# Differential attention: softmax normalisation and the two-map combination moved from before the value product to after it

A Trainium2 kernel in Tile, reviewed for correctness before it was run.

## The reference

~~~python
import math
import jax
import jax.numpy as jnp
from jax import lax
import numpy as np
D_MODEL = 1024
BATCH = 1
SEQ = 1024
DEPTH = 2
CTX_LEN = 256
GRID_W = 64
BLOCK = 128
WINDOW = 128
ROPE_BASE = 10000.0
NORM_EPS = 1e-6
NEG_INF = -1e30
F32 = jnp.float32
MIX_W = D_MODEL
RW_HEAD = 64
RW_W = MIX_W // 4
RW_HEADS = RW_W // RW_HEAD
RW_DECAY_LORA = 32
RW_ICLR_LORA = 32
RW_GATE_LORA = 64
RW_GN_EPS = 64e-5
DF_W = MIX_W // 4
DF_HEADS = 4
DF_V = DF_W // DF_HEADS
DF_QK = DF_V // 2
GQ_W = MIX_W - RW_W - DF_W
GQ_HEAD = 64
GQ_HEADS = GQ_W // GQ_HEAD
GQ_KV = 2
GQ_GROUP = GQ_HEADS // GQ_KV
D_FF = ((8 * D_MODEL // 3 + 127) // 128) * 128
IN_SIZES = (RW_W, RW_W, RW_W, RW_GATE_LORA, 2 * RW_DECAY_LORA, 2 * RW_ICLR_LORA,
            DF_HEADS * 2 * DF_QK, DF_HEADS * 2 * DF_QK, DF_W,
            GQ_HEADS * GQ_HEAD, GQ_KV * GQ_HEAD, GQ_KV * GQ_HEAD)
IN_W = sum(IN_SIZES)
kernel_name = 'hybrid_rwkv7_diffattn_swa_prefix_dit'
def rms_norm(x, g):
    xf = x.astype(F32)
    y = xf * lax.rsqrt(jnp.mean(xf * xf, axis=-1, keepdims=True) + NORM_EPS)
    return (y * g.astype(F32)).astype(x.dtype)
def dwconv3(x, w):
    xp = jnp.pad(x, ((0, 0), (1, 1), (0, 0)))
    return xp[:, :-2] * w[0] + xp[:, 1:-1] * w[1] + xp[:, 2:] * w[2]
def split_cols(p):
    cuts, off = [], 0
    for n in IN_SIZES[:-1]:
        off += n
        cuts.append(off)
    return jnp.split(p, cuts, axis=-1)
def axial_rope_tables(rows, dim):
    row = jnp.repeat(jnp.arange(rows, dtype=F32), GRID_W)
    col = jnp.tile(jnp.arange(GRID_W, dtype=F32), rows)
    n_freq = dim // 4
    inv = ROPE_BASE ** (-jnp.arange(n_freq, dtype=F32) / n_freq)
    ang = jnp.stack([row, col], axis=-1)[:, :, None] * inv
    return jnp.cos(ang), jnp.sin(ang)
def apply_axial_rope(x, cos, sin):
    shp = x.shape
    xs = x.astype(F32).reshape(shp[:3] + (2, 2, shp[-1] // 4))
    x1, x2 = xs[..., 0, :], xs[..., 1, :]
    cs, sn = cos[None, :, None], sin[None, :, None]
    out = jnp.stack([x1 * cs - x2 * sn, x2 * cs + x1 * sn], axis=-2)
    return out.reshape(shp).astype(x.dtype)
def rwkv_features(r, k, v, wd, ad, conv_w, w0, w_up, a0, a_up, k_k, k_a):
    B, T, _ = r.shape
    r, k, v = jnp.split(dwconv3(jnp.concatenate([r, k, v], axis=-1), conv_w).astype(F32), 3, axis=-1)
    wl = w0 + jnp.einsum('btdr,drc->btdc', jnp.tanh(wd.reshape(B, T, 2, RW_DECAY_LORA)), w_up)
    decay = jnp.exp(-jnp.exp(-jax.nn.softplus(-wl.astype(F32)) - 0.5))
    a = jax.nn.sigmoid((a0 + jnp.einsum('btdr,drc->btdc', ad.reshape(B, T, 2, RW_ICLR_LORA), a_up)).astype(F32))
    kk = (k * k_k).reshape(B, T, RW_HEADS, RW_HEAD)
    kk = kk / jnp.maximum(jnp.linalg.norm(kk, axis=-1, keepdims=True), 1e-12)
    kd = k[:, :, None] * (1.0 + (a - 1.0) * k_a)
    hd = lambda t: t.reshape(t.shape[:-1] + (RW_HEADS, RW_HEAD))
    return hd(r), hd(decay), hd(kd), hd(v), kk, hd(a)
def rwkv_scan(s0, decay, kd, v, kk, a, r):
    dir_tm = lambda t: jnp.stack([t[:, :, 0], t[:, ::-1, 1]], 0).transpose(2, 0, 1, 3, 4)
    both_tm = lambda t: jnp.stack([t, t[:, ::-1]], 0).transpose(2, 0, 1, 3, 4)
    emit = r is not None
    def step(state, inp):
        w_t, k_t, v_t, kk_t, a_t = inp[:5]
        sk = jnp.einsum('dbhvk,dbhk->dbhv', state, kk_t)
        state = (state * w_t[..., None, :] - sk[..., :, None] * (kk_t * a_t)[..., None, :]
                 + v_t[..., :, None] * k_t[..., None, :])
        out = jnp.einsum('dbhvk,dbhk->dbhv', state, inp[5]) if emit else None
        return state, out
    xs = (dir_tm(decay), dir_tm(kd), both_tm(v), both_tm(kk), dir_tm(a))
    if emit:
        xs = xs + (both_tm(r),)
    s_fin, o = lax.scan(step, s0, xs)
    if not emit:
        return s_fin, None
    return s_fin, (o[:, 0] + o[::-1, 1]).transpose(1, 0, 2, 3)
def rwkv_readout(o, r, kd, v, gd, g_up, r_k, ln_g, ln_b):
    B, T = o.shape[:2]
    mu = jnp.mean(o, axis=-1, keepdims=True)
    var = jnp.mean(jnp.square(o - mu), axis=-1, keepdims=True)
    o = ((o - mu) * lax.rsqrt(var + RW_GN_EPS)).reshape(B, T, RW_W) * ln_g + ln_b
    bonus = jnp.einsum('bthn,btdhn,hn->bth', r, kd, r_k.astype(F32))[..., None] * v
    g = jax.nn.sigmoid(gd) @ g_up
    return (o + bonus.reshape(B, T, RW_W)) * g
def diff_core(q, k, v, lam):
    s = jnp.einsum('bqhmd,bkhmd->bhmqk', q, k, preferred_element_type=F32) * (DF_QK ** -0.5)
    p = jax.nn.softmax(s, axis=-1)
    p = p[:, :, 0] - lam * p[:, :, 1]
    return jnp.einsum('bhqk,bkhd->bqhd', p.astype(v.dtype), v)
def diff_attention(q, k, v, qc, kc, vc, cos, sin, lam_vecs, norm_g, lam_init, emit_ctx):
    B, S, _ = q.shape
    nb = S // BLOCK
    qk_shape = lambda t: t.reshape(t.shape[:2] + (DF_HEADS, 2, DF_QK))
    v_shape = lambda t: t.reshape(t.shape[:2] + (DF_HEADS, DF_V))
    rope = lambda t: apply_axial_rope(t.reshape(B, S, DF_HEADS * 2, DF_QK), cos, sin).reshape(B, S, DF_HEADS, 2, DF_QK)
    lv = lam_vecs.astype(F32)
    lam = jnp.exp(jnp.sum(lv[0] * lv[1])) - jnp.exp(jnp.sum(lv[2] * lv[3])) + lam_init
    kc, vc = qk_shape(kc), v_shape(vc)
    k_all = jnp.concatenate([kc, rope(k)], axis=1)
    v_all = jnp.concatenate([vc, v_shape(v)], axis=1)
    q_blocks = rope(q).reshape(B, nb, BLOCK, DF_HEADS, 2, DF_QK).swapaxes(0, 1)
    o = lax.map(lambda qb: diff_core(qb, k_all, v_all, lam), q_blocks)
    o = o.swapaxes(0, 1).reshape(B, S, DF_HEADS, DF_V)
    head_out = lambda t: (rms_norm(t, norm_g) * (1.0 - lam_init)).reshape(t.shape[:2] + (DF_W,))
    oc = head_out(diff_core(qk_shape(qc), kc, vc, lam)) if emit_ctx else None
    return head_out(o), oc
def band_blocks(t, nb):
    tb = t.reshape((t.shape[0], nb, BLOCK) + t.shape[2:])
    tp = jnp.pad(tb, ((0, 0), (1, 1), (0, 0), (0, 0), (0, 0)))
    return jnp.concatenate([tp[:, :-2], tp[:, 1:-1], tp[:, 2:]], axis=2)
def window_gqa(q, k, v, qc, kc, vc, cos, sin, sink, emit_ctx):
    B, S, _ = q.shape
    C = kc.shape[1]
    nb = S // BLOCK
    scale = GQ_HEAD ** -0.5
    q = apply_axial_rope(q.reshape(B, S, GQ_HEADS, GQ_HEAD), cos, sin).reshape(B, nb, BLOCK, GQ_KV, GQ_GROUP, GQ_HEAD)
    k = apply_axial_rope(k.reshape(B, S, GQ_KV, GQ_HEAD), cos, sin)
    v = v.reshape(B, S, GQ_KV, GQ_HEAD)
    kc = kc.reshape(B, C, GQ_KV, GQ_HEAD)
    vc = vc.reshape(B, C, GQ_KV, GQ_HEAD)
    sink_l = sink.reshape(GQ_KV, GQ_GROUP)[..., None, None].astype(F32)
    kw, vw = band_blocks(k, nb), band_blocks(v, nb)
    s_loc = jnp.einsum('bnqkgd,bnskd->bnkgqs', q, kw, preferred_element_type=F32) * scale
    blk = jnp.arange(nb)[:, None, None]
    qpos = blk * BLOCK + jnp.arange(BLOCK)[None, :, None]
    kpos = (blk - 1) * BLOCK + jnp.arange(3 * BLOCK)[None, None, :]
    mask = (jnp.abs(kpos - qpos) <= WINDOW) & (kpos >= 0) & (kpos < S)
    s_loc = jnp.where(mask[None, :, None, None], s_loc, NEG_INF)
    s_ctx = jnp.einsum('bnqkgd,bckd->bnkgqc', q, kc, preferred_element_type=F32) * scale
    s_snk = jnp.broadcast_to(sink_l, s_ctx.shape[:-1] + (1,))
    p = jax.nn.softmax(jnp.concatenate([s_snk, s_ctx, s_loc], axis=-1), axis=-1).astype(v.dtype)
    o = (jnp.einsum('bnkgqc,bckd->bnqkgd', p[..., 1:1 + C], vc)
         + jnp.einsum('bnkgqs,bnskd->bnqkgd', p[..., 1 + C:], vw))
    oc = None
    if emit_ctx:
        qcs = qc.reshape(B, C, GQ_KV, GQ_GROUP, GQ_HEAD)
        sc = jnp.einsum('bqkgd,bckd->bkgqc', qcs, kc, preferred_element_type=F32) * scale
        snk = jnp.broadcast_to(sink_l, sc.shape[:-1] + (1,))
        pc = jax.nn.softmax(jnp.concatenate([snk, sc], axis=-1), axis=-1)[..., 1:].astype(vc.dtype)
        oc = jnp.einsum('bkgqc,bckd->bqkgd', pc, vc).reshape(B, C, GQ_W)
    return o.reshape(B, S, GQ_W), oc
def conv_ffn(h, w_gate, w_up, w_down, conv_w, conv_b):
    gate = dwconv3(h @ w_gate, conv_w) + conv_b
    return (jax.nn.silu(gate) * (h @ w_up)) @ w_down
def setup_inputs(seed: int = 0) -> dict:
    key = jax.random.key(seed)
    ks = iter(jax.random.split(key, 28))
    nrm = lambda shape, s: jax.random.normal(next(ks), shape, F32) * s
    L, D = DEPTH, D_MODEL
    return {
        'x': nrm((BATCH, SEQ, D), 1.0),
        'c': nrm((BATCH, D), 1.0),
        'ctx': nrm((BATCH, CTX_LEN, D), 1.0),
        'c_ctx': nrm((D,), 1.0),
        'ada_w': nrm((L, D, 6 * D), 0.5 * D ** -0.5),
        'ada_b': nrm((L, 6 * D), 0.02),
        'norm_g': 1.0 + nrm((L, 4, D), 0.05),
        'w_in': nrm((L, D, IN_W), D ** -0.5),
        'w_out': nrm((L, MIX_W, D), MIX_W ** -0.5),
        'rw_conv': nrm((L, 3, 3 * RW_W), 0.6),
        'rw_w0': -2.5 + nrm((L, 2, RW_W), 1.5),
        'rw_w_up': nrm((L, 2, RW_DECAY_LORA, RW_W), 0.5 * RW_DECAY_LORA ** -0.5),
        'rw_a0': nrm((L, 2, RW_W), 0.5),
        'rw_a_up': nrm((L, 2, RW_ICLR_LORA, RW_W), 0.5 * RW_ICLR_LORA ** -0.5),
        'rw_g_up': nrm((L, RW_GATE_LORA, RW_W), RW_GATE_LORA ** -0.5),
        'rw_k_k': 0.85 + nrm((L, RW_W), 0.05),
        'rw_k_a': 1.0 + nrm((L, RW_W), 0.05),
        'rw_r_k': nrm((L, RW_HEADS, RW_HEAD), 0.1),
        'rw_ln_g': 1.0 + nrm((L, RW_W), 0.05),
        'rw_ln_b': nrm((L, RW_W), 0.02),
        'df_lambda': nrm((L, 4, DF_QK), 0.1),
        'df_norm_g': 1.0 + nrm((L, DF_V), 0.05),
        'gq_sink': nrm((L, GQ_HEADS), 0.5),
        'ff_w_gate': nrm((L, D, D_FF), D ** -0.5),
        'ff_w_up': nrm((L, D, D_FF), D ** -0.5),
        'ff_w_down': nrm((L, D_FF, D), D_FF ** -0.5),
        'ff_conv_w': nrm((L, 3, D_FF), 0.6),
        'ff_conv_b': nrm((L, D_FF), 0.02),
    }
def reference(x, c, ctx, c_ctx, ada_w, ada_b, norm_g, w_in, w_out,
              rw_conv, rw_w0, rw_w_up, rw_a0, rw_a_up, rw_g_up, rw_k_k, rw_k_a, rw_r_k, rw_ln_g, rw_ln_b,
              df_lambda, df_norm_g, gq_sink,
              ff_w_gate, ff_w_up, ff_w_down, ff_conv_w, ff_conv_b):
    B, S, D = x.shape
    rows = S // GRID_W
    cos_df, sin_df = axial_rope_tables(rows, DF_QK)
    cos_gq, sin_gq = axial_rope_tables(rows, GQ_HEAD)
    s_zero = jnp.zeros((2, B, RW_HEADS, RW_HEAD, RW_HEAD), F32)
    xc = ctx
    for l in range(DEPTH):
        last = l == DEPTH - 1
        lam_init = 0.8 - 0.6 * math.exp(-0.3 * l)
        mod = (jax.nn.silu(c) @ ada_w[l] + ada_b[l]).reshape(B, 1, 6, D)
        mod_c = (jax.nn.silu(c_ctx) @ ada_w[l] + ada_b[l]).reshape(6, D)
        sh1, sc1, ga1, sh2, sc2, ga2 = (mod[:, :, i] for i in range(6))
        sh1c, sc1c, ga1c, sh2c, sc2c, ga2c = (mod_c[i] for i in range(6))
        h = rms_norm(x, norm_g[l, 0]) * (1.0 + sc1) + sh1
        hc = rms_norm(xc, norm_g[l, 0]) * (1.0 + sc1c) + sh1c
        p = split_cols(h @ w_in[l])
        pc = split_cols(hc @ w_in[l])
        rw_args = (rw_conv[l], rw_w0[l], rw_w_up[l], rw_a0[l], rw_a_up[l], rw_k_k[l], rw_k_a[l])
        rd_args = (rw_g_up[l], rw_r_k[l], rw_ln_g[l], rw_ln_b[l])
        r_c, dec_c, kd_c, v_c, kk_c, a_c = rwkv_features(pc[0], pc[1], pc[2], pc[4], pc[5], *rw_args)
        s_ctx, o_c = rwkv_scan(s_zero, dec_c, kd_c, v_c, kk_c, a_c, None if last else r_c)
        r_x, dec_x, kd_x, v_x, kk_x, a_x = rwkv_features(p[0], p[1], p[2], p[4], p[5], *rw_args)
        _, o_x = rwkv_scan(s_ctx, dec_x, kd_x, v_x, kk_x, a_x, r_x)
        y_a = rwkv_readout(o_x, r_x, kd_x, v_x, p[3], *rd_args)
        y_b, yc_b = diff_attention(p[6], p[7], p[8], pc[6], pc[7], pc[8], cos_df, sin_df,
                                   df_lambda[l], df_norm_g[l], lam_init, not last)
        y_c, yc_c = window_gqa(p[9], p[10], p[11], pc[9], pc[10], pc[11], cos_gq, sin_gq,
                               gq_sink[l], not last)
        y = jnp.concatenate([y_a.astype(x.dtype), y_b.astype(x.dtype), y_c.astype(x.dtype)], axis=-1) @ w_out[l]
        x = x + ga1 * rms_norm(y, norm_g[l, 1])
        h2 = rms_norm(x, norm_g[l, 2]) * (1.0 + sc2) + sh2
        x = x + ga2 * rms_norm(conv_ffn(h2, ff_w_gate[l], ff_w_up[l], ff_w_down[l], ff_conv_w[l], ff_conv_b[l]),
                               norm_g[l, 3])
        if not last:
            y_ac = rwkv_readout(o_c, r_c, kd_c, v_c, pc[3], *rd_args)
            yc = jnp.concatenate([y_ac.astype(xc.dtype), yc_b.astype(xc.dtype), yc_c.astype(xc.dtype)], axis=-1) @ w_out[l]
            xc = xc + ga1c * rms_norm(yc, norm_g[l, 1])
            h2c = rms_norm(xc, norm_g[l, 2]) * (1.0 + sc2c) + sh2c
            xc = xc + ga2c * rms_norm(conv_ffn(h2c, ff_w_gate[l], ff_w_up[l], ff_w_down[l], ff_conv_w[l], ff_conv_b[l]),
                                      norm_g[l, 3])
    return x
_first_inputs = setup_inputs
def setup_inputs(seed=0):
    import zlib
    import numpy as np
    out = dict(_first_inputs(seed))
    spreads = {}
    factors = {'rw_w_up': 4.984,
     'rw_k_k': 5.064,
     'rw_k_a': 3.167,
     'rw_ln_g': 5.649,
     'rw_ln_b': 8.0,
     'df_lambda': 3.886,
     'df_norm_g': 3.522,
     'gq_sink': 8.0,
     'ff_conv_b': 8.0}
    for name, (base, spread) in spreads.items():
        noise = np.random.default_rng([zlib.crc32(name.encode()), seed]).standard_normal(out[name].shape)
        drawn = base * np.exp(spread * noise) if base else spread * noise
        out[name] = jnp.asarray(drawn.astype(out[name].dtype))
    for name, factor in factors.items():
        out[name] = (out[name] * factor).astype(out[name].dtype)
    return out
_narrow_inputs = setup_inputs
def setup_inputs(seed=0):
    out = dict(_narrow_inputs(seed))
    wider = {'rw_k_k': 6.69, 'rw_ln_g': 4.19, 'rw_ln_b': 6.45, 'df_norm_g': 3.93, 'gq_sink': 12.0}
    for name, times in wider.items():
        mean = out[name].mean()
        out[name] = (mean + times * (out[name] - mean)).astype(out[name].dtype)
    return out
_drawn_inputs = setup_inputs
def setup_inputs(seed=0):
    import zlib
    import numpy as np
    out = dict(_drawn_inputs(seed))
    spreads = {}
    factors = {}
    for name, (base, spread) in spreads.items():
        noise = np.random.default_rng([zlib.crc32(name.encode()), seed]).standard_normal(out[name].shape)
        drawn = base * np.exp(spread * noise) if base else spread * noise
        out[name] = jnp.asarray(drawn.astype(out[name].dtype))
    for name, factor in factors.items():
        out[name] = (out[name] * factor).astype(out[name].dtype)
    return out
~~~

## The kernel before

This version passed the check below.

Parts that the change does not touch are left out, as marked.

~~~python
import itertools
import math
from contextlib import ExitStack
import numpy as np
import concourse.bass as bass
import concourse.tile as tile
from concourse import mybir
from concourse._compat import with_exitstack
F32 = mybir.dt.float32
F32R = mybir.dt.float32r
BF16 = mybir.dt.bfloat16
I32 = mybir.dt.int32
AF = mybir.ActivationFunctionType
ALU = mybir.AluOpType
AX = mybir.AxisListType
PSUM = bass.MemoryType.PSUM
DRAM = bass.MemoryType.DRAM
D = 1024
T = 1280
NT = 10
NCTX = 2
KD = 8
DFF = 2816
NF = DFF // 128
NEPS = 1e-6
GEPS = 64e-5
CDEC = -0.5 * math.exp(-0.5)
NEG = -1e30
SEGS = ((0, 256), (256, 1024))
DEPTH = 2
IB = 1
QR = 'sync'
QA = 'sync'
QN = 'sync'
QI = 'gpsimd'
SA = (6, 4)
SB = (7, 7)
LAG = 2
VT = ((), (1,3))
YB = 2
QB = 1
PKB = 12
SHARE = 1.0
AHD = (0.3, 0.3)
AHG = (0.05, 0.05)
LEAD = (2, 2)
GQL = (2, 2)
ADS = (4, 4)
HPG = (0, 0)
HPA = (0, 0)
ABF = 8
NLO = "vp"
QF = "sync"
OPX = (1, 3, 5, 7)
VHB = 1
QSB = 3
PTB = 3
GPB = 4
TL = True
BASE = ("hA0", "fB", "x", "xj", "h")
DLD = (1, 1)
OPB = 1, 3, 3
ED = "p"
EX = "v"
EY = "v"
EZ = "p"
ES = "p"
EM = "v"
E1 = "p"
E2 = "v"
E3 = "p"
E4 = "v"
HB = 2
MRB = "od"
UFB = "ds"
ODB = 1
XB = 2
RRB = 2
PCP = ()
GRAM = 2
ADB = 0
HPO = (4000, 1000)
INV = ('pvp', 'vpp')
RSP = ""
GXB = 2
GDL = (4, 4)
GHI = "v"
GLO = "p"
RT = "x", "x", "dr", "dh", "dl"
NX = 2
FA = 2
RB = 3
UB = 2
DF_HEADS = 4
DF_SCALE = 32 ** -0.5
LN2 = math.log(2.0)
GQ_SCALE = 64 ** -0.5
def host_consts():
    f = np.float32
    out = {}
    out["k_ident"] = np.eye(128, dtype=f)
    s = np.arange(64)
    strict = (s[:, None] < s[None, :]).astype(f)
    incl = (s[:, None] <= s[None, :]).astype(f)
    gm = np.zeros((128, 2, 128), f)
    for u in range(2):
        m_p = strict
        m_q = incl if u < 1 else incl[:, ::-1]
        gm[:64, u, 64:] = m_p
        gm[:64, u, :64] = m_q
        gm[64:, u, 64:] = -0.5 * m_p
# ... lines 112 to 148 left out
class K:
    def __init__(self, ctx, tc, a, out, stop=None):
# ... lines 151 to 153 left out
        self.cp = ec(tc.tile_pool(name="const", bufs=1))
        self.dp = ec(tc.tile_pool(name="dram", bufs=1, space=DRAM))
        self.sp = ec(tc.tile_pool(name="small", bufs=1))
# ... lines 157 to 162 left out
    def sbuf(self, name, tags=(), side="left"):
        es = ExitStack()
        p = es.enter_context(self.tc.tile_pool(name=name, bufs=1, reuse_waits="tile", side=side))
# ... lines 166 to 171 left out
    def psum(self, name, banks, side="left"):
        es = ExitStack()
        self.pp = p = es.enter_context(self.tc.tile_pool(name=name, bufs=1, space=PSUM, reuse_waits="tile", side=side))
# ... lines 175 to 178 left out
    def al(self, tag, shape, bufs=1, dt=F32, n=None):
        return self.pools.get(tag, self.mp).tile(shape, dt, tag=tag, bufs=bufs, name=self.nm(n or tag))
    def sm(self, shape, tag, bufs=2, dt=F32):
        return self.sp.tile(shape, dt, tag=tag, bufs=bufs, name=self.nm(tag))
    def bk(self, n):
        pool, tag, bufs = self.banks[n if n in self.banks else None]
        return pool.tile([128, 512], F32, tag=tag, bufs=bufs, name=self.nm(n))
    def dram(self, shape, n):
        return self.dp.tile(shape, F32, name=n, tag=n)
    def load(self, out, in_, q=None):
        (q or self.nc.sync).dma_start(out=out, in_=in_)
    def rsqrt(self, y, ss, scale, eps, n, op1=ALU.add, tag="n"):
        v = self.nc.vector
        p = ss.shape[0]
        h = self.sm([128, 8], (tag if tag in "do" else "n") + "h", RB)[:p, :n]
        it = self.sm([128, 8], (tag if tag in "do" else "n") + "i", RB, I32)[:p, :n]
        t = self.sm([128, 8], (tag if tag in "do" else "n") + "t", RB)[:p, :n]
        v.tensor_scalar(out=t, in0=ss, scalar1=scale, scalar2=eps, op0=ALU.mult, op1=op1)
        v.tensor_scalar(out=it, in0=t.bitcast(I32), scalar1=1, scalar2=None, op0=ALU.arith_shift_right)
        v.tensor_scalar(out=y.bitcast(I32), in0=it, scalar1=-1.0, scalar2=float(0x5F3759DF), op0=ALU.mult, op1=ALU.add)
        v.tensor_scalar(out=h, in0=t, scalar1=-0.5, scalar2=None, op0=ALU.mult)
        for _ in range(3):
# ... lines 201 to 209 left out
    def split(self, hi, lo, src, eh, el):
# ... lines 211 to 217 left out
        e = nc.vector if el == "v" else nc.gpsimd
        e.tensor_tensor(out=lo, in0=src, in1=hi, op=ALU.subtract)
    def mm3(self, out, lh, ll, rh, rl, first, last):
        mm = self.nc.tensor.matmul
        mm(out, lh, rh, start=first, stop=False)
        mm(out, lh, rl, start=False, stop=False)
        mm(out, ll, rh, start=False, stop=last)
    def consts(self):
        nc, a = self.nc, self.a
        self.ident = self.cp.tile([128, 128], F32, name="ident", tag="ident")
        self.load(self.ident, a["k_ident"])
        self.scr_mod = [self.dram([2, 6144], f"scr_mod{l}") for l in range(DEPTH)]
        self.scr_raw = self.dram([6, 128, T], "scr_raw")
# ... lines 231 to 247 left out
        ps = self.bk("c")
        nc.tensor.transpose(ps[:, :16], t, self.ident[:16, :16])
        self.sT = self.cp.tile([128, 8, 2], F32, name="sT", tag="sT")
        nc.vector.tensor_copy(self.sT.rearrange("p k s -> p s k"), ps[:, :16].rearrange("p (s k) -> p s k", s=2))
    def ada(self, l, chunks, bufs):
        nc, a = self.nc, self.a
        for j in chunks:
            ps = self.bk("ada")
            c = slice(j * 256, j * 256 + 256)
            for i in range(4):
                w = self.al("aw", [128, 2, 256], bufs)
                self.load(w, a["ada_w"][l, 256 * i:256 * i + 256, c].rearrange("(k p) c -> p k c", p=128))
                for k in range(2):
                    for q in range(4):
                        nc.tensor.matmul(ps[32 * q:32 * q + 2, 0:64], self.sT[:, 2 * i + k], w[:, k, 64 * q:64 * q + 64],
                                         start=i + k == 0, stop=i + k == 4)
            m = self.al("am", [128, 64], 2)
# ... lines 265 to 279 left out
    def ada_first(self):
# ... lines 281 to 305 left out
        A = self.sm([128, 2, 8], "modA", 2)
# ... lines 307 to 309 left out
    def modT(self, l, part):
# ... lines 311 to 320 left out
        A = self.sm([128, 2, 8], "modA", 2)
# ... lines 322 to 444 left out
    GROUPS = (((2, 3, 4), (0, 1)), ((5, 6, 7), (8, 9)))
# ... lines 446 to 543 left out
    ATTN = ((0, [(960, 512)]), (512, [(1472, 256), (2240, 256)]), (1024, [(1728, 512)]))
    def attn_proj(self, l, g, W0=None, done=None):
# ... lines 546 to 548 left out
        for base, cols in self.ATTN:
            W = W0 if W0 and base == 0 else self.wchunk(l, cols)
# ... lines 551 to 600 left out
    def in_rwkv(self, l, g):
        last = l == DEPTH - 1
        hv = (0,) if last and g == 0 else (1, 0)
        W = self.wchunk(l, [(512, 448)])
# ... lines 605 to 607 left out
        W = self.wchunk(l, [(0, 512)])
# ... lines 609 to 627 left out
    def in_first(self, l, src, done):
        A, SH = self.mod
# ... lines 630 to 646 left out
    BATCH = ((0, 1, 2, 3), (4, 5, 6, 7, 16, 17, 18, 19), (8, 9, 10, 11, 12, 13, 14, 15))
# ... lines 648 to 671 left out
    def rw_begin(self):
        two = lambda: [[[None] * 5 for _ in range(2)] for _ in range(2)]
        return dict(v=[self.al("rv", [128, T], 2) for _ in range(2)], pq=two(), kb=two(), R=None,
                    G=[None] * 20, wa={},
# ... lines 676 to 796 left out
    def rw_inverse(self, b):
# ... lines 798 to 800 left out
        N = self.al("N", [128, 32, 32])[:n]
        self.load(N, self.scr_n[b, :n * 1024].rearrange("(p i j) -> p i j", i=32, j=32), getattr(nc, QI))
        Y = self.al("Y", [128, 32, 32])[:n]
# ... lines 804 to 820 left out
    def rw_gram(self, st, s):
# ... lines 822 to 825 left out
        G = st["G"][s] = self.al("G", [128, 8, 128], self.GB)
# ... lines 827 to 840 left out
        XT = st["XT"]
# ... lines 842 to 852 left out
    GB, XTB, RTB = 2, 1, 6
# ... lines 854 to 875 left out
    def rw_step(self, st, s, last):
# ... lines 877 to 880 left out
        R = st["R"]
        wc = st["wc"][:, s].rearrange("p c d -> p (c d)")
        CD = [(ct, d, (2 * ct + d) * 128) for ct in range(2) for d in range(2)]
# ... lines 884 to 943 left out
    def rw_readout(self, st, tiles, tag="rt", bufs=6, end=False):
        nc = self.nc
        vv, gp, act, mm = nc.vector, nc.vector if end else nc.gpsimd, nc.scalar, nc.tensor.matmul
        tmp = lambda sh, n, dt=F32: self.al(tag, sh, bufs, dt, n)
        sl = slice(tiles[0], tiles[1] + 1, tiles[1] - tiles[0])
# ... lines 949 to 955 left out
        x8 = xm.rearrange("p t (a v) -> p (t a) v", v=64)
        bc = lambda ap, n: ap.unsqueeze(2).broadcast_to([128, n, 64])
        vv.tensor_reduce(out=m, in_=x8, axis=AX.X, op=ALU.add)
        vv.tensor_scalar(out=m, in0=m, scalar1=1.0 / 64, scalar2=None, op0=ALU.mult)
        gp.tensor_tensor(out=x8, in0=x8, in1=bc(m, 8), op=ALU.subtract)
        sq = tmp([128, 8, 64], "gsq")
        act.activation(sq, x8, AF.Square)
# ... lines 963 to 967 left out
        for i in range(2):
            gp.tensor_tensor(out=xm, in0=xm, in1=self.lnp[:, i:i + 1].broadcast_to([128, 2, 256]), op=(ALU.mult, ALU.add)[i])
        pv = self.bk("vt")
        bv = tmp([128, 2, 4, 64], "bv")
        for ct in range(2):
            for i, t in enumerate(tiles):
                c = (2 * ct + i) * 128
                nc.tensor.transpose(pv[:, c:c + 128], st["v"][ct][:, t * 128:t * 128 + 128], self.ident)
            vv.tensor_tensor(out=bv[:, :, 2 * ct:2 * ct + 2], in0=pv[:, ct * 256:ct * 256 + 256].rearrange("p (t h v) -> p t h v", t=2, h=2),
                             in1=st["bon"][ct].rearrange("p (t h) -> p t h", h=2)[:, sl].unsqueeze(3).broadcast_to([128, 2, 2, 64]),
                             op=ALU.mult)
        gp.tensor_tensor(out=x8, in0=x8, in1=bv.rearrange("p t a v -> p (t a) v"), op=ALU.add)
# ... lines 980 to 986 left out
    def sooner(self, g, offset):
        while True:
            with self.tc.high_priority(offset) if offset else ExitStack():
                x = next(g, self)
            if x is self:
# ... lines 992 to 1000 left out
    EARLY = ("rv", "cols", "gmask", "tri", "lora", "w0b", "raw", "rk", "wa", "r1", "th", "rt", "pkA", "pkC", "N", "Y", "invt")
# ... lines 1002 to 1042 left out
                for _ in range(rate):
                    next(gen, None)
            if s in (3, 7):
                tg(gen)
                if s == 7 and not last:
                    tg(read((0, 1)))
                self.rw_kv(st, s + 1)
                self.rw_gram(st, s + 1)
            if s == 15:
                side[16] = side[17] = (read((4, 5), (6, 7)), 2)
            if s == 17:
                tg(side[17][0])
                side[18] = (read((3, 8)), 1)
        tg(side[18][0])
        tg(read((2, 9), end=True))
    DF_TAGS = ("ks", "qs", "p", "vh", "dy", "dsq", "doT", "mask8d", "fold", "dnm", "dL", "dmn", "dtot", "dnl", "lni", "lne", "dss", "drs", "ms",
               "aw", "am", "ab")
    def cast(self, out, in_):
        self.nc.gpsimd.dma_start(out=out, in_=in_)
    def ones(self, k, r):
        self.nc.gpsimd.memset(k[r:r + 8].bitcast(F32), 1.0)
    def max_rows(self, q, r, nm, n, mask, bank="mT"):
        nc = self.nc
        ms = self.al("ms", [128, 8], 3, F32R)
        if n < 4:
            nc.gpsimd.memset(ms.bitcast(F32), 0.0)
        nc.vector.tensor_copy(ms[:, 0:n], nm)
        nc.vector.tensor_tensor(out=ms[:, 4:4 + n], in0=nm, in1=ms[:, 0:n], op=ALU.subtract)
        ps = self.bk(bank)
        nc.tensor.matmul(ps[r:r + 8, 0:128], ms.bitcast(F32), self.ident, start=True, stop=True)
        nc.vector.tensor_tensor(out=q[r:r + 8].rearrange("p (b t) -> p b t", b=n),
                                in0=ps[r:r + 8, 0:128].unsqueeze(1).broadcast_to([8, n, 128]),
                                in1=mask[r:r + 8, 0:n].unsqueeze(2).broadcast_to([8, n, 128]), op=ALU.mult)
    def unflip(self, o, n, d, tag, bank="yT"):
        nc = self.nc
# ... lines 1078 to 1080 left out
        for i in range(n):
            nc.tensor.transpose(ps[:, i * d:i * d + d], s[:, i * 128:i * 128 + 128], self.ident[0:d, 0:d])
        return ps[:, :n * d].rearrange("p (t d) -> p t d", t=n)
    DELAY = 3
    def streams(self, units, late, lead, ahead):
        n = len(units)
        total = [sum(u[2 + i] for u in units) for i in range(2)]
        gen, num, cost = [None, None], [0, 0], [0.0, 0.0]
        while num[1] < n:
# ... lines 1090 to 1093 left out
            if gen[i] is None:
                if i == 0 and units[num[0]][4]:
                    self.flush(late, 0)
                gen[i] = units[num[i]][i]()
            c = next(gen[i], None)
# ... lines 1099 to 1101 left out
            else:
                cost[i] += c
                yield c
        self.flush(late, 0)
    @staticmethod
    def blend(*gs):
# ... lines 1108 to 1112 left out
                gs.remove(x)
            else:
                x[0] += c / x[2]
    @staticmethod
    def limit(g, cost):
        while cost > 0:
            c = next(g, None)
            if c is None:
                return
            cost -= c
            yield c
    @staticmethod
    def flush(late, n):
        while len(late) > n:
            late.pop(0)()
    def neg_log(self, y, L, n):
        v = self.nc.vector
        it = self.al("lni", [128, 8], 2, I32)[:, :n]
        e = self.al("lne", [128, 8], 2)[:, :n]
        v.tensor_copy(y, L.bitcast(I32))
        v.tensor_scalar(out=y, in0=y, scalar1=-LN2 / (1 << 23), scalar2=LN2 * (127 - 0.043), op0=ALU.mult, op1=ALU.add)
        for _ in range(3):
            self.nc.scalar.activation(e, y, AF.Exp)
            v.tensor_tensor(out=e, in0=e, in1=L, op=ALU.mult)
            v.scalar_tensor_tensor(out=y, in0=y, scalar=1.0, in1=e, op0=ALU.add, op1=ALU.subtract)
    def df_units(self, l, late):
        nc = self.nc
        vv, act, gp, mm = nc.vector, nc.scalar, nc.gpsimd, nc.tensor.matmul
        last = l == DEPTH - 1
        units = {}
        groups = [(2, 4), (6, 4)] if last else [(0, 2), (2, 4), (6, 4)]
        for hd in range(DF_HEADS):
            hs = {}
            def head(hd=hd, hs=hs):
                self.flush(late, 0)
                k = self.al("ks", [128, 2, T], 1, F32R)
                self.cast(k[0:96], self.scr_df[1, hd].rearrange("m r t -> r m t"))
                self.ones(k, 96)
                hs["K"] = [k[:, m] for m in range(2)]
                hs["v"] = self.al("vh", [128, NT, 64], VHB)
                self.load(hs["v"], self.scr_v[hd].rearrange("(t p) d -> p t d", p=128))
            def finish(o, t0, nt, hd=hd):
                y = self.al("dy", [128, 4, 64], 1)[:, :nt]
                vv.tensor_copy(y, o)
                sq = self.al("dsq", [128, 4, 64], 1)[:, :nt]
                gp.tensor_tensor(out=sq, in0=y, in1=y, op=ALU.mult)
                ss, rs = self.al("dss", [128, 4], 2)[:, :nt], self.al("drs", [128, 4], 2)[:, :nt]
                vv.tensor_reduce(out=ss, in_=sq, axis=AX.X, op=ALU.add)
                self.rsqrt(rs, ss, 1.0 / 64, NEPS, nt, tag="d")
                gp.tensor_tensor(out=sq, in0=y, in1=rs.unsqueeze(2).broadcast_to([128, nt, 64]), op=ALU.mult)
                gp.tensor_tensor(out=sq, in0=sq, in1=self.dng.unsqueeze(1).broadcast_to([128, nt, 64]), op=ALU.mult)
                self.load(self.scr_y[t0 * 128:(t0 + nt) * 128, 256 + hd * 64:320 + hd * 64].rearrange("(t p) d -> p t d", p=128), sq)
            for gi, (t0, nt) in enumerate(groups):
                nk = 2 if t0 < NCTX else NT
                us = {}
                def scores(t0=t0, nt=nt, nk=nk, us=us, hs=hs, first=gi == 0, head=head, hd=hd):
                    if first:
                        head()
                    w = nk * 128
                    tok = slice(t0 * 128, (t0 + nt) * 128)
                    q = self.al("qs", [128, 2, 512], QSB, F32R)
                    self.cast(q[0:96, :, :nt * 128], self.scr_df[0, hd, :, :, tok].rearrange("m r t -> r m t"))
                    us["q"] = [q[:, m, :nt * 128] for m in range(2)]
                    nc_ = 3 if nk > 2 else 1
                    nm, L = (self.al(n, [128, nc_, 2, nt], 3) for n in ("dnm", "dL"))
                    K2 = hs["K"]
                    def chunk(c, m, i, s):
                        act.activation(s, s, AF.Exp, bias=nm[:, c, m, i:i + 1],
                                       accum_out=L[:, c, m, i:i + 1])
                    for b in range(0, nt, 2):
                        for m in range(2):
                            s = self.bk("ds")
                            for i in range(2):
                                mm(s[:, i * 256:i * 256 + 256], us["q"][m][0:96, (b + i) * 128:(b + i) * 128 + 128], K2[m][0:96, 0:256],
                                   start=True, stop=True)
                            vv.tensor_reduce(out=nm[:, 0, m, b:b + 2], in_=s.rearrange("p (i k) -> p i k", i=2), axis=AX.X,
# ... lines 1189 to 1194 left out
                        for i in range(b, b + 2):
                            for m in range(2):
                                for c in range(2):
                                    s = self.bk("ds")
                                    mm(s, us["q"][m][0:96, i * 128:i * 128 + 128], K2[m][0:96, 256 + 512 * c:768 + 512 * c],
                                       start=True, stop=True)
                                    vv.tensor_reduce(out=nm[:, 1 + c, m, i:i + 1], in_=s, axis=AX.X, op=ALU.max, negate=True)
                                    chunk(1 + c, m, i, s)
                                    yield 0.55
                    f = lambda t: t.rearrange("p m b -> p (m b)")
                    rows, tot = f(nm[:, 0]), f(L[:, 0])
                    if nc_ > 1:
                        rows, tot = (f(self.al(n, [128, 2, nt], 3)) for n in ("dmn", "dtot"))
                        f4 = lambda t: t.rearrange("p c m b -> p c (m b)")
                        vv.tensor_tensor(out=rows, in0=f(nm[:, 0]), in1=f(nm[:, 1]), op=ALU.min)
                        vv.tensor_tensor(out=rows, in0=rows, in1=f(nm[:, 2]), op=ALU.min)
                        vv.tensor_tensor(out=f4(nm), in0=rows.unsqueeze(1).broadcast_to([128, 3, 2 * nt]), in1=f4(nm), op=ALU.subtract)
                        act.activation(nm, nm, AF.Exp)
                        vv.tensor_tensor(out=L, in0=L, in1=nm, op=ALU.mult)
                        vv.tensor_tensor(out=tot, in0=f(L[:, 0]), in1=f(L[:, 1]), op=ALU.add)
                        vv.tensor_tensor(out=tot, in0=tot, in1=f(L[:, 2]), op=ALU.add)
                    nl = f(self.al("dnl", [128, 2, nt], 3))
                    self.neg_log(nl, tot, 2 * nt)
                    vv.tensor_tensor(out=rows, in0=nl, in1=rows, op=ALU.add)
                    for m in range(2):
                        self.max_rows(us["q"][m], 96, rows[:, m * nt:m * nt + nt], nt, self.mask8d, MRB)
                    yield 0.5
                def values(t0=t0, nt=nt, nk=nk, us=us, hs=hs, finish=finish):
                    w = nt * 128
                    v = hs["v"]
                    o = self.bk("od")
                    pair = []
                    def result():
                        s = self.al("doT", [128, 512], 1)[:, :w]
                        act.activation(s, o[:, :w], AF.Copy)
                        u = self.bk(UFB)
                        for i in range(nt):
                            mm(u[:, i * 64:i * 64 + 64], s[:, i * 128:i * 128 + 128], self.fold, start=True, stop=True)
                        finish(u[:, :nt * 64].rearrange("p (t d) -> p t d", t=nt), t0, nt)
                    for j in range(nk):
                        p = self.al("p", [128, 2, 512], PTB)
                        for m in range(2):
                            s = self.bk("ds")
                            mm(s[:, :w], hs["K"][m][0:104, j * 128:j * 128 + 128], us["q"][m][0:104, :w], start=True, stop=True)
                            act.activation(p[:, m, :w], s[:, :w], AF.Exp)
                        if j in PCP:
                            gp.tensor_scalar(out=p[:, 1, :w], in0=p[:, 1, :w], scalar1=self.nlam, scalar2=None, op0=ALU.mult)
                            gp.tensor_tensor(out=p[:, 0, :w], in0=p[:, 0, :w], in1=p[:, 1, :w], op=ALU.add)
                        else:
                            vv.scalar_tensor_tensor(out=p[:, 0, :w], in0=p[:, 1, :w], scalar=self.nlam, in1=p[:, 0, :w], op0=ALU.mult, op1=ALU.add)
                        pair.append((j, p))
                        def product(pair=tuple(pair)):
                            for j, p in pair:
                                r = 64 * (j % 2)
                                mm(o[r:r + 64, :w], v[:, j], p[:, 0, :w], start=j < 2, stop=j >= nk - 2)
                            if j == nk - 1:
                                result()
                        if j % 2:
                            late.append(product)
                            pair.clear()
                        self.flush(late, DLD[l])
                        yield 1.7 if nt == 4 else 0.9
                units[hd, gi] = (scores, values, *((13.0, 17.0) if nk > 2 else (2.5, 2.0)))
        n = len(groups)
        return [units[h, g] + (0 if g else h * n,) for h in range(DF_HEADS) for g in range(n)]
    def gq_units(self, l, late):
        nc = self.nc
        vv, act, gp, mm = nc.vector, nc.scalar, nc.gpsimd, nc.tensor.matmul
        t1 = 2 if l == DEPTH - 1 else 0
        units = []
        H = [{}, {}]
        for qt, g in ((qt, g) for qt in range(t1, NT) for g in range(2)):
            hs = H[g]
            def head(g=g, hs=hs):
                hs["K"] = []
                for i in range(2):
                    kk = self.al("hA0", [128, 768], 8, F32R, "kg"), self.al("fB", [128, 512], 8, F32R, "kg")
                    hs["K"].append(kk)
                    r = 128 - 64 * i
                    for k, tok in zip(kk, (slice(0, 768), slice(768, T))):
# ... lines 1275 to 1283 left out
                hs["v"] = [x[:, i] for x in v for i in range(x.shape[1])]
            us = {}
            kts = [0, 1] + (list(range(max(qt - 1, 2), min(qt + 1, NT - 1) + 1)) if qt >= NCTX else [])
            def scores(g=g, qt=qt, kts=kts, us=us, hs=hs, head=head):
                if qt == t1:
                    head()
                KH, KL = hs["K"]
                q = self.al(*(("x" if qt % 2 else "fraw", [128, 2, 512], 2) if l == DEPTH - 1 else ("x", [128, 2, 512], 3)), F32R, "gq")
                q1, q2 = us["q1"], us["q2"] = q[:, 0], q[:, 1]
                if qt >= NCTX and self.band3 is None:
                    self.band3 = self.al("band3", [128, 384], 1, F32R)
# ... lines 1295 to 1300 left out
                def prod(o, h, k0, n):
                    hc = slice(h * 128, h * 128 + 128)
                    for i0, i1 in ((k0, min(k0 + n, 6)), (max(k0, 6), k0 + n)):
                        if i0 < i1:
                            c, x = slice((i0 % 6) * 128, (i0 % 6 + i1 - i0) * 128), slice((i0 - k0) * 128, (i1 - k0) * 128)
                            mm(o[:, x], q1[:, hc], KH[i0 // 6][:, c], start=True, stop=False)
                            mm(o[:, x], q2[0:64, hc], KL[i0 // 6][0:64, c], start=False, stop=True)
# ... lines 1308 to 1313 left out
                if nloc:
                    for h in range(4):
# ... lines 1316 to 1320 left out
                        yield 0.5
                nm = us["nm"] = self.al("gnm", [128, 4], 3)
                vv.tensor_tensor(out=nm, in0=m2[:, 0], in1=self.nsink[:, 4 * g:4 * g + 4], op=ALU.min)
                if nloc:
# ... lines 1325 to 1327 left out
            def values(g=g, qt=qt, kts=kts, us=us, hs=hs):
                KH, KL = hs["K"]
                q1, q2 = us["q1"], us["q2"]
                o = self.bk("o")
                def result():
                    es = self.al("ges", [128, 4], 2)
                    vv.scalar_tensor_tensor(out=es, in0=us["nm"], scalar=GQ_SCALE, in1=self.sink[:, 4 * g:4 * g + 4], op0=ALU.mult, op1=ALU.add)
                    act.activation(es, es, AF.Exp)
                    u = self.unflip(o, 4, 65, "xj")
                    vv.tensor_tensor(out=es, in0=u[:, :, 64], in1=es, op=ALU.add)
                    vv.reciprocal(out=es, in_=es)
                    y = self.al("gy", [128, 4, 64], 1)
                    vv.tensor_tensor(out=y, in0=u[:, :, 0:64], in1=es.unsqueeze(2).broadcast_to([128, 4, 64]), op=ALU.mult)
                    self.load(self.scr_y[qt * 128:qt * 128 + 128, 512 + g * 256:768 + g * 256], y.rearrange("p h d -> p (h d)"))
                for i, kt in enumerate(kts):
# ... lines 1343 to 1345 left out
                    if mask:
                        b = (qt - kt + 1) * 128
                        mm(s.rearrange("p (h t) -> p h t", h=4), self.identr,
                           self.band3[:, b:b + 128].unsqueeze(1).broadcast_to([128, 4, 128]), start=True, stop=False)
                    mm(s, KH[kt // 6][:, c], q1, start=not mask, stop=False)
                    mm(s, KL[kt // 6][0:72, c], q2[0:72], start=False, stop=True)
                    x = self.al("gx", [128, 512], GXB)
                    p = self.al("gp", [128, 2, 512], GPB, F32R)
                    act.activation(x, s, AF.Exp, scale=GQ_SCALE)
                    self.split(p[:, 1], p[:, 0], x, GHI, GLO)
                    def product(i=i, kt=kt, p=p):
                        v = hs["v"][kt]
                        mm(o[0:65], v[:, 0:65], p[:, 1], start=i == 0, stop=False)
                        mm(o[0:64], v[:, 65:129], p[:, 1], start=False, stop=False)
                        mm(o[0:65], v[:, 0:65], p[:, 0], start=False, stop=i == len(kts) - 1)
                        if i == len(kts) - 1:
                            result()
                    late.append(product)
                    self.flush(late, GDL[l])
                    yield 1.4
            units.append((scores, values, 3.3, 6.5, 0))
        return units
    def post(self, y, ss, rs, gate, x, out, junk):
# ... lines 1369 to 1380 left out
    def op_weights(self, l):
# ... lines 1382 to 1387 left out
        for i, t in enumerate(slots):
# ... lines 1389 to 1397 left out
            self.split(hi, lo, r, "a", "v" if k % 2 else "p")
            self.W[h].append((hi, lo))
            yield
    def outproj(self, l, src, dst, A2):
# ... lines 1402 to 1405 left out
        rest = todo[-1][1]
        self.rs, sums = self.sm([128, NT], "rows", 2), self.sm([128, 2, NT], "rsum", 1)
        def rows(t0, t1):
            nc.vector.tensor_tensor(out=sums[:, 0, t0:t1], in0=sums[:, 0, t0:t1], in1=sums[:, 1, t0:t1], op=ALU.add)
            self.rsqrt(self.rs[:, t0:t1], sums[:, 0, t0:t1], 1.0 / D, NEPS, t1 - t0)
        def head(t):
            y = self.al("fraw", [128, D], 2, n="y") if last else self.al("y", [128, D], OPB[1])
# ... lines 1413 to 1454 left out
        for t0, t1, p in todo:
            rows(t0, t1)
            self.together(p)
        def finish():
            end()
            rows(rest, NT)
        return blk, finish
    FFN = (
# ... lines 1463 to 1582 left out
    PROD = dict(P1=("11", "11"), P2=("12", "21"), P3=("S4", "22"), P4=("22", "T4"), P5=("S1", "T1"), P6=("S2", "T2"), P7=("S3", "T3"))
    ORDER = ("P1", "P2", "P6", "P3", "P7", "P4", "P5")
    FIRST = ("P1", "P2", "P3", "P7", "P6", "P4", "P5")
    LAST = ("P6", "P5", "P4", "P1", "P2", "P3", "P7")
    def gate_up(self, f, order, blk, res):
# ... lines 1588 to 1591 left out
        W = 2 * n
# ... lines 1593 to 1621 left out
        P = {}
# ... lines 1623 to 1675 left out
    def ffn_last(self, l, src, A, SH, blk, todo, rows):
# ... lines 1677 to 1680 left out
        W = 2 * n
# ... lines 1682 to 1707 left out
        yield
        def operands(f, t0):
            r, x = ft([128, D], "dr", 3), ft([128, 512], "ar", 3)
            self.load(r, a["ff_w_down"][l, f * 128:f * 128 + 128, :])
# ... lines 1712 to 1761 left out
    def ffn(self, l, src, A, SH, dst, nxt, before):
# ... lines 1763 to 1770 left out
        W = 2 * n
# ... lines 1772 to 1774 left out
        before()
        nrs = None if last else self.sm([128, NT], "rows", 2)
        for g in range(2):
            blk = nxt
# ... lines 1779 to 1807 left out
            def down(f0, fin=iter(()), side=iter(())):
                for i, (t, c) in enumerate(tiles):
                    for h in range(2):
# ... lines 1811 to 1817 left out
                        if f0 == 0:
                            if h == 0:
                                ys.append(ft([128, D], "yacc", 5))
                            vv.tensor_copy(ys[i][:, hs], ps)
                        else:
                            vv.tensor_tensor(out=ys[i][:, hs], in0=ps, in1=ys[i][:, hs], op=ALU.add)
                    next(fin, None)
            def finish(tags, gt, g=g, tiles=tiles, ys=ys):
                gate = None
                xs = []
                for i, (t, c) in enumerate(tiles):
                    x = self.al(tags[i], [128, D], dict(dr=1, wraw=3, x=3).get(tags[i], 2), n="res")
                    self.load(x, self.xsrc(src, t))
                    xs.append(x)
                sums, rs = self.sm([128, 2, 8], "fss", 1), self.sm([128, 8], "frs", 1)
                k = len(tiles)
# ... lines 1834 to 1891 left out
            else:
                fin = finish(["wraw", "wraw", "dr", "dh", "dl"], "wraw")
                next(fin)
                self.rs = nrs
                side = iter(()) if last else K.chain(self.in_start(l + 1, dst), self.in_weights(l + 1))
                down(NF - 2, fin, side)
                K.together(fin, side)
            done = finish
    def run(self):
        for l in range(DEPTH):
# ... lines 1902 to 1916 left out
            self.in_second(l, src)
            in_a.close()
            base.close()
            mx_a = self.sbuf(f"mxa{l}", self.EARLY)
            self.together(self.attn_proj(l, 1), self.sooner(self.rw_first(l, last), HPA[l]))
            for es in p_in + in_b[::-1]:
                es.close()
            df_s = self.sbuf(f"df{l}", self.DF_TAGS, "right")
            df_p = self.psum(f"pd{l}", {**{n: ("x", XB) for n in (("ds", "op") if ADB else ("ds", "ada", "op"))}, **{n: ("o", ODB) for n in (("od", "yTo", "o") if ODB + XB > 3 else ("od", "yTo"))}}, "right")
            mx_b = self.sbuf(f"mxb{l}")
            p_m = self.psum(f"pm{l}", {**({"ada": ("a", 1)} if ADB else {}), **{n: ("y", YB) for n in ("y", "gv")},
                                       **{n: ("q", QB) for n in ("kn", "wl", "kk", "az", "cum", "bon", "sys", "vt", "gate")}})
            self.at_params(l)
            self.rw_rest(l, last)
            self.mask8d = self.mask("mask8d", 96)
            self.fold = self.al("fold", [128, 64])
            for i in range(2):
                self.nc.gpsimd.tensor_copy(self.fold[64 * i:64 * i + 64], self.ident[64 * i:64 * i + 64, 64 * i:64 * i + 64])
            ada = self.ada(1, range(8, 24), 4) if last else K.chain(self.ada(0, range(8, 24), 4), self.ada(1, range(8), 4))
            late = []
            units = self.df_units(l, late)
            with self.tc.high_priority(HPO[l]) if HPO[l] else ExitStack():
                K.blend((self.streams(units, late, LEAD[l], AHD[l]), sum(u[2] + u[3] for u in units)),
                        (ada, ADS[l] * (16 if last else 24)))
            for es in (p_m, p_r, mx_b, mx_a, df_s):
                es.close()
            base = self.sbuf(f"base{l + 1}", BASE)
            in_a = self.sbuf(f"keep{l}", ("fwh", "fraw"))
            if last:
                self.xb = 2
                at_s = self.sbuf(f"at{l}")
                ff_r = self.sbuf(f"ffr{l}", ("fu",), "right")
                ff_w = self.sbuf(f"ffw{l}", ("wo", "dr"), "right")
# ... lines 1950 to 1957 left out
            self.gq_consts()
            late = []
            with self.tc.high_priority(HPG[l]) if HPG[l] else ExitStack():
                K.together(self.streams(self.gq_units(l, late), late, GQL[l], AHG[l]))
            steps = self.op_weights(l)
            for _ in range(12 if last else 13):
# ... lines 1964 to 1978 left out
            ff_t = self.sbuf(f"fft{l}", ("T2", "T14"), "right")
            with self.psum(f"pf{l}", {"m": ("m", 4), "hTp": ("m", 4)}, "right"):
                self.ffn(l, mid, *A2, dst, hT, end)
            for es in (ff_t, ff_r, p_b, ff_c, ff_a):
                es.close()
    def last_layer(self, l, src, mid, A2, df_p, op_e, ff_w):
        blk, todo, rows = self.outproj(l, src, mid, A2)
        df_p.close()
        with self.psum(f"pf{l}", {"m": ("m", 4)}, "right"):
            ffn = self.ffn_last(l, mid, *A2, blk, todo, rows)
            next(ffn)
            op_e.close()
            ff_w.close()
            with self.sbuf(f"fft{l}", ("T2", "T14", "cv"), "right"):
                next(ffn)
            with self.sbuf(f"ffd{l}", ("dr", "dd", "ar", "ag"), "right"):
                next(ffn)
ARGS = ["x", "c", "ctx", "c_ctx", "ada_w", "ada_b", "norm_g", "w_in", "w_out", "rw_conv", "rw_w0", "rw_w_up",
        "rw_a0", "rw_a_up", "rw_g_up", "rw_k_k", "rw_k_a", "rw_r_k", "rw_ln_g", "rw_ln_b", "df_lambda",
        "df_norm_g", "gq_sink", "ff_w_gate", "ff_w_up", "ff_w_down", "ff_conv_w", "ff_conv_b"]
CONSTS = ["k_ident", "k_gmask", "k_tri", "k_cols", "k_band", "k_mask8", "k_rope_df", "k_rope_gq"]
# ... lines 2000 to 2003 left out
def kernel(**inputs):
# ... lines 2005 to 2011 left out
    for name in ARGS + CONSTS:
        arr = np.ascontiguousarray(np.asarray(inputs[name] if name in ARGS else hc[name]))
        arrays[f"in_{name}_dram"] = arr
        args.append(nc.dram_tensor(f"in_{name}_dram", arr.shape, _mybir.dt.from_np(arr.dtype), kind="ExternalInput").ap())
    args.append(nc.dram_tensor("out_0_dram", (1, 1024, 1024), F32, kind="ExternalOutput").ap())
    with _tile.TileContext(nc, schedule_with_timeline_sim=True) as tc:
        kernel_body(tc, *args)
    r = _run(nc, [arrays], core_ids=[0])
    return r.results[0]["out_0_dram"]
~~~

## The change

The scores pass no longer computes a logarithm of the softmax sum. It keeps the reciprocal sums, with the second map's already multiplied by minus lambda, and puts only the row maxima into the extra query rows. The values pass multiplies the unnormalised exponentials of both maps with V, map 0 into PSUM partitions 0-63 and map 1 into 64-127. One 128-wide transpose per token tile then puts both maps side by side, where a broadcast multiply and an add combine them. This removes the Newton iterations for the logarithm, the per-key-tile vector combine and the fold matrix.

~~~diff
--- before.py
+++ after.py
@@ -75,9 +75,8 @@
 UFB = "ds"
 ODB = 1
 XB = 2
 RRB = 2
-PCP = ()
 GRAM = 2
 ADB = 0
 HPO = (4000, 1000)
 INV = ('pvp', 'vpp')
@@ -92,9 +91,8 @@
 RB = 3
 UB = 2
 DF_HEADS = 4
 DF_SCALE = 32 ** -0.5
-LN2 = math.log(2.0)
 GQ_SCALE = 64 ** -0.5
 def host_consts():
     f = np.float32
     out = {}
@@ -1054,9 +1052,9 @@
                 tg(side[17][0])
                 side[18] = (read((3, 8)), 1)
         tg(side[18][0])
         tg(read((2, 9), end=True))
-    DF_TAGS = ("ks", "qs", "p", "vh", "dy", "dsq", "doT", "mask8d", "fold", "dnm", "dL", "dmn", "dtot", "dnl", "lni", "lne", "dss", "drs", "ms",
+    DF_TAGS = ("ks", "qs", "p", "vh", "dy", "dsq", "doT", "mask8d", "dnm", "dL", "dmn", "dtot", "dnl", "dss", "drs", "ms",
                "aw", "am", "ab")
     def cast(self, out, in_):
         self.nc.gpsimd.dma_start(out=out, in_=in_)
     def ones(self, k, r):
@@ -1124,18 +1122,8 @@
     @staticmethod
     def flush(late, n):
         while len(late) > n:
             late.pop(0)()
-    def neg_log(self, y, L, n):
-        v = self.nc.vector
-        it = self.al("lni", [128, 8], 2, I32)[:, :n]
-        e = self.al("lne", [128, 8], 2)[:, :n]
-        v.tensor_copy(y, L.bitcast(I32))
-        v.tensor_scalar(out=y, in0=y, scalar1=-LN2 / (1 << 23), scalar2=LN2 * (127 - 0.043), op0=ALU.mult, op1=ALU.add)
-        for _ in range(3):
-            self.nc.scalar.activation(e, y, AF.Exp)
-            v.tensor_tensor(out=e, in0=e, in1=L, op=ALU.mult)
-            v.scalar_tensor_tensor(out=y, in0=y, scalar=1.0, in1=e, op0=ALU.add, op1=ALU.subtract)
     def df_units(self, l, late):
         nc = self.nc
         vv, act, gp, mm = nc.vector, nc.scalar, nc.gpsimd, nc.tensor.matmul
         last = l == DEPTH - 1
@@ -1150,11 +1138,13 @@
                 self.ones(k, 96)
                 hs["K"] = [k[:, m] for m in range(2)]
                 hs["v"] = self.al("vh", [128, NT, 64], VHB)
                 self.load(hs["v"], self.scr_v[hd].rearrange("(t p) d -> p t d", p=128))
-            def finish(o, t0, nt, hd=hd):
+            def finish(u, r, t0, nt, hd=hd):
+                t = self.al("doT", [128, 512], 1)[:, :nt * 128].rearrange("p (b m d) -> p b m d", b=nt, m=2)
+                vv.tensor_tensor(out=t, in0=u, in1=r.rearrange("p (m b) -> p b m", m=2).unsqueeze(3).broadcast_to([128, nt, 2, 64]), op=ALU.mult)
                 y = self.al("dy", [128, 4, 64], 1)[:, :nt]
-                vv.tensor_copy(y, o)
+                gp.tensor_tensor(out=y, in0=t[:, :, 0], in1=t[:, :, 1], op=ALU.add)
                 sq = self.al("dsq", [128, 4, 64], 1)[:, :nt]
                 gp.tensor_tensor(out=sq, in0=y, in1=y, op=ALU.mult)
                 ss, rs = self.al("dss", [128, 4], 2)[:, :nt], self.al("drs", [128, 4], 2)[:, :nt]
                 vv.tensor_reduce(out=ss, in_=sq, axis=AX.X, op=ALU.add)
@@ -1212,47 +1202,38 @@
                         act.activation(nm, nm, AF.Exp)
                         vv.tensor_tensor(out=L, in0=L, in1=nm, op=ALU.mult)
                         vv.tensor_tensor(out=tot, in0=f(L[:, 0]), in1=f(L[:, 1]), op=ALU.add)
                         vv.tensor_tensor(out=tot, in0=tot, in1=f(L[:, 2]), op=ALU.add)
-                    nl = f(self.al("dnl", [128, 2, nt], 3))
-                    self.neg_log(nl, tot, 2 * nt)
-                    vv.tensor_tensor(out=rows, in0=nl, in1=rows, op=ALU.add)
+                    r = us["r"] = f(self.al("dnl", [128, 2, nt], 5))
+                    vv.reciprocal(out=r, in_=tot)
+                    vv.tensor_scalar(out=r[:, nt:], in0=r[:, nt:], scalar1=self.nlam, scalar2=None, op0=ALU.mult)
                     for m in range(2):
                         self.max_rows(us["q"][m], 96, rows[:, m * nt:m * nt + nt], nt, self.mask8d, MRB)
                     yield 0.5
                 def values(t0=t0, nt=nt, nk=nk, us=us, hs=hs, finish=finish):
                     w = nt * 128
                     v = hs["v"]
                     o = self.bk("od")
-                    pair = []
                     def result():
                         s = self.al("doT", [128, 512], 1)[:, :w]
                         act.activation(s, o[:, :w], AF.Copy)
                         u = self.bk(UFB)
                         for i in range(nt):
-                            mm(u[:, i * 64:i * 64 + 64], s[:, i * 128:i * 128 + 128], self.fold, start=True, stop=True)
-                        finish(u[:, :nt * 64].rearrange("p (t d) -> p t d", t=nt), t0, nt)
+                            nc.tensor.transpose(u[:, i * 128:i * 128 + 128], s[:, i * 128:i * 128 + 128], self.ident)
+                        finish(u[:, :w].rearrange("p (b m d) -> p b m d", b=nt, m=2), us["r"], t0, nt)
                     for j in range(nk):
                         p = self.al("p", [128, 2, 512], PTB)
                         for m in range(2):
                             s = self.bk("ds")
                             mm(s[:, :w], hs["K"][m][0:104, j * 128:j * 128 + 128], us["q"][m][0:104, :w], start=True, stop=True)
                             act.activation(p[:, m, :w], s[:, :w], AF.Exp)
-                        if j in PCP:
-                            gp.tensor_scalar(out=p[:, 1, :w], in0=p[:, 1, :w], scalar1=self.nlam, scalar2=None, op0=ALU.mult)
-                            gp.tensor_tensor(out=p[:, 0, :w], in0=p[:, 0, :w], in1=p[:, 1, :w], op=ALU.add)
-                        else:
-                            vv.scalar_tensor_tensor(out=p[:, 0, :w], in0=p[:, 1, :w], scalar=self.nlam, in1=p[:, 0, :w], op0=ALU.mult, op1=ALU.add)
-                        pair.append((j, p))
-                        def product(pair=tuple(pair)):
-                            for j, p in pair:
-                                r = 64 * (j % 2)
-                                mm(o[r:r + 64, :w], v[:, j], p[:, 0, :w], start=j < 2, stop=j >= nk - 2)
+                        def product(j=j, p=p):
+                            i1 = mm(o[64:128, :w], v[:, j], p[:, 1, :w], start=j == 0, stop=j == nk - 1)
+                            with self.tc.issue_after(i1.ins):
+                                mm(o[0:64, :w], v[:, j], p[:, 0, :w], start=j == 0, stop=j == nk - 1)
                             if j == nk - 1:
                                 result()
-                        if j % 2:
-                            late.append(product)
-                            pair.clear()
+                        late.append(product)
                         self.flush(late, DLD[l])
                         yield 1.7 if nt == 4 else 0.9
                 units[hd, gi] = (scores, values, *((13.0, 17.0) if nk > 2 else (2.5, 2.0)))
         n = len(groups)
@@ -1928,11 +1909,8 @@
                                        **{n: ("q", QB) for n in ("kn", "wl", "kk", "az", "cum", "bon", "sys", "vt", "gate")}})
             self.at_params(l)
             self.rw_rest(l, last)
             self.mask8d = self.mask("mask8d", 96)
-            self.fold = self.al("fold", [128, 64])
-            for i in range(2):
-                self.nc.gpsimd.tensor_copy(self.fold[64 * i:64 * i + 64], self.ident[64 * i:64 * i + 64, 64 * i:64 * i + 64])
             ada = self.ada(1, range(8, 24), 4) if last else K.chain(self.ada(0, range(8, 24), 4), self.ada(1, range(8), 4))
             late = []
             units = self.df_units(l, late)
             with self.tc.high_priority(HPO[l]) if HPO[l] else ExitStack():
~~~

## The check

The check is the build for the chip, then a run in the instruction-level simulator with its race detector on. The run must end, and the outputs must be finite and agree with the reference within bounds. The ways it can end:

A. it passes
B. a data race: two accesses to the same memory (SBUF, PSUM or DRAM) that nothing orders, a PSUM bank conflict among them
C. a semaphore race: a wait that different increments can meet, or an increment or clear that is not ordered with a wait and can change what the wait sees
D. deadlock or hang: instructions wait on each other for ever, whether the build finds the cycle, the simulator stops, or the run times out
E. NaN or inf turns up in an output or on the way
F. wrong values: finite, but they differ from the reference by more than the check allows
G. a read of memory that was never written or still holds another tile's data, or an access out of bounds
H. the build refuses the kernel: no space, an operand or instruction that the hardware rules do not allow, or a check of the builder such as low-precision accumulation
I. the chip stops the program with an error

## The review, before the run

**Algebra.** `rows` holds negated maxima and is no longer changed in place. For `nc_ > 1` it is the minimum over the three chunks, and `L` is rescaled by `exp(rows - nm)` before the sum, so `tot` matches that maximum. The values pass computes exp(s - M) ≤ 1. The result is o0/tot0 + nlam·o1/tot1, the old p0 + nlam·p1 after V. `tot` is about 1 or more because one term is exp(0), so `vv.reciprocal` cannot give inf. Both versions build the extra query rows from a hi/lo pair, so precision there is unchanged.

**Layout.** `tot` is ordered `(m b)`, so `r[:, nt:]` is map 1 and gets `nlam`. `o[0:64]` takes `p[:, 0]` and `o[64:128]` takes `p[:, 1]`. Transposing block i gives token rows with columns `(m d)`, which matches `"p (b m d) -> p b m d"`. The `r` view `"p (m b) -> p b m"`, broadcast over 64, has three free dimensions. `rw_readout` already uses that form with `unsqueeze(3).broadcast_to([128, 2, 2, 64])`. For nt = 4, `u` is 512 fp32 columns, exactly one bank.

**PSUM accumulation in `o`.** Two groups are open in one bank, and each has its own `start=j == 0`. The Trainium skill, "PSUM — Partial Sum Buffer", says a first matmul clears the bits of the bank only in the 32-partition quadrants it writes. Partitions 0-63 and 64-127 share no quadrant. The old code also held two groups in these halves, started at j = 0 and j = 1. Every column of both halves is written before `act.activation(s, o[:, :w], AF.Copy)`. The transposes into `u` each start afresh and nothing accumulates there.

**Engine rules.** The multiply in `finish` has one PSUM input (`u`) and one SBUF input (`r`). The same skill page allows one PSUM tensor input for VectorE. The add and square on `gp` touch only SBUF.

**`doT`, one slot, now two tiles per unit.** `s` is read by the transposes. `t` is first written by a multiply that reads `u`, so it already depends on those transposes. `t` is freed by the `gp` add, and the next unit's `s` waits for that. The chain is s, u, t, next s, with no cycle.

**`dnl`, five slots.** `r` now lives from the scores to `finish`. With `LEAD` 2, the live ones are at most the unit whose result is still in `late`, the current one, two ahead and one starting. That is five; in addition `qs` has three slots and bounds the lead.

**`p`, three slots.** `DLD` is 1, so one product is pending. The pending tile, the new tile and one draining make three. Each `product` binds `j` and `p` as defaults, so late execution sees the right tile.

**`od`, one slot, shared with `max_rows`.** This deserves the least trust. A `max_rows` bank traced while `o` of unit n is open waits for that `o`. Values of unit n+1 may need those rows for their first `ds` tiles, and `u` of unit n follows those tiles in the same tag. Release of `o` needs only the last products and the ScalarE copy into `doT`, and no further `ds` slot. So `o` frees, `max_rows` runs, the `ds` tiles are written and drained, and then `u` gets its slot. The last product of n needs only p tiles already produced. No cycle closes.

**`issue_after(i1.ins)`.** It adds an ordering edge between two PE instructions. The first does not depend on the second, so it cannot close a loop. `result()` lies outside the block.

**Head change.** `head` still flushes `late` before rewriting `ks` and `vh`, so every pending product that reads the old V is traced before the new V is written.

**Removed names.** `fold`, `lni`, `lne`, `neg_log`, `PCP` and `LN2` have no remaining use in the code shown. A use of `fold`, `neg_log`, `PCP` or `LN2` in an omitted line would stop the build. SBUF use falls: `fold` alone was 256 bytes per partition, while two more `dnl` slots hold 64 bytes of data.

**Small unit.** For nk = 2, start falls on j = 0 and stop on j = 1, and `rows` and `tot` are views of `nm` and `L`. This is fine.

Chances: A 0.88, B 0.01, C 0.005, D 0.035, E 0.01, F 0.025, G 0.01, H 0.02, I 0.005.

Forecast: A.

## The result

The version passed the check. It also gave the right result on a Trainium2 chip.

## Which parts matter

Each of these was run through the same check:

- the change without its part at lines 79 to 79 (from `PCP = ()`) of the kernel before: passed the check

## Why

The version passed the check and gave the right result on a Trainium2 chip. What follows is why the riskiest places hold. Each slip named below is reasoning and was not run.

**Two accumulation groups in `o`.** Map 1 goes to `o[64:128, :w]` and map 0 to `o[0:64, :w]`, each with `start=j == 0, stop=j == nk - 1`. A start clears written-bits only in the 32-partition quadrants it writes, and the halves share no quadrant. The slip close at hand was the old flag `start=j < 2`. It was right when even and odd tiles went to different halves. Here every tile goes to both halves, so a start at j = 1 would drop tile 0's contribution.

**Late execution of the product.** `DLD` is 1, so within a unit `product` for j runs after trip j+1 has appended its own, unless a full flush comes first. `def product(j=j, p=p)` binds the values of its own trip. Without the defaults it would use the next trip's tile and index. In code order, at most two `p` tiles wait for a product before one is popped, against `PTB = 3`.

**Normalisation layout.** `r` is stored `(m b)`, and `r[:, nt:]` takes `nlam`, so only map 1 is scaled by it. `finish` reads `r.rearrange("p (m b) -> p b m", m=2)` against `u` in `(b m d)` order, which is what a 128-wide transpose per token tile produces. Reading `r` as `(b m)` would pair wrong sums with wrong columns.

**The same maximum in both passes.** `rows` is now left as the negated maximum. With three chunks `L` is rescaled to it before `tot` is summed; with one chunk `L` already refers to it. `max_rows` puts the same maximum, as a hi/lo pair, into the query rows. The numerator and the reciprocal therefore share one reference.

**`doT`, one slot for `s` and then `t`.** In code order the transposes read `s`, the multiply reads `u` and writes `t`, and the `gp` add reads `t`. The waiter `t` comes after the holder `s`. The last readers of `s` are the transposes that the multiply needs anyway.

**`od`, one slot.** The holder `o` of unit n is first written by that unit's first product. A `max_rows` traced after that write, for a later unit, waits for it. `o` is released by `act.activation(s, o[:, :w], AF.Copy)`, which needs the last product and the `doT` slot, and neither depends on that `max_rows`. The change keeps this structure; the kernel before also kept `o` open in `od` across `max_rows`.

**Removed names.** The build accepted the kernel without `fold`, `neg_log` and `LN2`. Keeping `PCP = ()` also passed. That shows only that leaving this constant in does not make the check fail.

**What is not settled.** No run shows whether `issue_after(i1.ins)` is needed for correctness. The two matmuls write disjoint partitions. No run shows whether `dnl` needs five slots, and part of `streams`, which sets how far the scores run ahead, is left out. Any gain in speed is not shown either.

## On a chip

A simulator pass alone leaves open whether silicon keeps the two groups in `o` apart as the simulator does. The Trainium skill, "PSUM — Partial Sum Buffer", reports measurements on trn2 that a first matmul clears bits only in the bank and quadrants it writes, and the chip result given here was right. How the kernel behaves under other timings on a chip rests on nothing shown.

## The review in hindsight

The forecast was right. The deciding step was the one on `o`: "Partitions 0-63 and 64-127 share no quadrant." It closes the most likely route to wrong values, since both maps now start their own group at j = 0 in one bank. The layout check of `(m b)` against `(b m d)` closed another, and the chain "s, u, t, next s" closed a slot cycle over `doT`.

The review named the shared `od` slot as the least trusted place and followed it to the release of `o`, which is the right test for a slot cycle.

One step is softer than it reads. "That is five" for `dnl` is a bound argued from `LEAD` and the `qs` slots, not a count over the trips of `streams`, part of whose body is left out. In the code shown only the multiply in `finish` reads the finished `r`, but no run tried a smaller count.

## What to carry to other kernels

When work moves from before an accumulating matmul to after it, recheck the start flag of every group: a flag that was right for alternating halves is wrong when every trip writes both halves. Check that groups open together in one bank, each with its own start, share no 32-partition quadrant. Then match the stored order of each per-row factor to the order of the columns it multiplies. For a slot shared by two uses, write down holder and waiter in code order and confirm that the holder's release does not need the waiter.
